# A change to a kernel

A Trainium2 kernel in Tile. Each change is traced through the code before it is run; then its result is given, and at the end why.

## The inputs

From the reference program:

~~~python
D_MODEL = 2048
BATCH = 1
SEQ = 256
DEPTH = 1
DEC_BATCH = 8
DEC_SEQ = 16
PAST_LEN = 128
CHUNK = 64
D_POOL = D_MODEL
POOL_WINDOWS = (2, 4, 8, 16)
N_POOL_GROUPS = len(POOL_WINDOWS)
POOL_GROUP = D_POOL // N_POOL_GROUPS
POOL_KEEP = max(POOL_WINDOWS) - 1
D_INNER = 2 * D_MODEL
SSD_HEAD_DIM = 64
SSD_HEADS = D_INNER // SSD_HEAD_DIM
SSD_GROUPS = 8
HEADS_PER_GROUP = SSD_HEADS // SSD_GROUPS
D_STATE = 128
CONV_W = 4
D_CONV = D_INNER + 2 * SSD_GROUPS * D_STATE
SSD_CHUNK = CHUNK
NORM_GROUP = D_INNER // SSD_GROUPS
D_FF = 4 * D_MODEL
N_BRANCH = 2
OFF_POOL = 0
OFF_Z = OFF_POOL + D_POOL
OFF_XBC = OFF_Z + D_INNER
OFF_DT = OFF_XBC + D_CONV
OFF_GATE = OFF_DT + SSD_HEADS
IN_COLS = OFF_GATE + N_BRANCH * D_MODEL
EPS = 1e-6
kernel_name = 'hybrid_pool_ssd_stream_step'
_drawn_inputs = setup_inputs
def setup_inputs(seed: int = 0) -> dict:
    key = jax.random.key(seed)
    ks = jax.random.split(key, 24)
    f32 = jnp.float32
    nrm = lambda k, shape, s: jax.random.normal(k, shape, f32) * s
    dt0 = jnp.exp(jax.random.uniform(ks[9], (DEPTH, SSD_HEADS), f32, math.log(1e-3), math.log(1e-1)))
    return {
        'x_prompt': nrm(ks[0], (BATCH, SEQ, D_MODEL), 1.0),
        'x_sample': nrm(ks[1], (DEC_BATCH, DEC_SEQ, D_MODEL), 1.0),
        'state_pool': nrm(ks[2], (DEPTH, DEC_BATCH, POOL_KEEP, D_POOL), 1.0),
        'state_conv': nrm(ks[3], (DEPTH, DEC_BATCH, CONV_W - 1, D_CONV), 1.0),
        'state_ssm': nrm(ks[4], (DEPTH, DEC_BATCH, SSD_HEADS, SSD_HEAD_DIM, D_STATE), 0.1),
        'w_in': nrm(ks[5], (DEPTH, D_MODEL, IN_COLS), D_MODEL ** -0.5),
        'pool_w': nrm(ks[6], (DEPTH, N_POOL_GROUPS, POOL_GROUP, POOL_GROUP), POOL_GROUP ** -0.5),
        'pool_scale': 1.0 + nrm(ks[7], (DEPTH, D_POOL), 0.1),
        'conv_w': nrm(ks[8], (DEPTH, CONV_W, D_CONV), CONV_W ** -0.5),
        'conv_b': nrm(ks[10], (DEPTH, D_CONV), 0.01),
        'dt_bias': dt0 + jnp.log(-jnp.expm1(-dt0)),
        'a_log': jnp.log(jax.random.uniform(ks[11], (DEPTH, SSD_HEADS), f32, 1.0, 16.0)),
        'd_skip': 1.0 + nrm(ks[12], (DEPTH, SSD_HEADS), 0.1),
        'ssd_norm': 1.0 + nrm(ks[13], (DEPTH, D_INNER), 0.1),
        'w_pool_proj': nrm(ks[14], (DEPTH, D_POOL, D_MODEL), D_POOL ** -0.5),
        'w_ssd_proj': nrm(ks[15], (DEPTH, D_INNER, D_MODEL), D_INNER ** -0.5),
        'w_out': nrm(ks[16], (DEPTH, D_MODEL, D_MODEL), D_MODEL ** -0.5),
        'g_mix_pre': 1.0 + nrm(ks[17], (DEPTH, D_MODEL), 0.1),
        'g_mix_post': 1.0 + nrm(ks[18], (DEPTH, D_MODEL), 0.1),
        'w_up': nrm(ks[19], (DEPTH, D_MODEL, D_FF), D_MODEL ** -0.5),
        'w_down': nrm(ks[20], (DEPTH, D_FF, D_MODEL), D_FF ** -0.5),
        'g_mlp_pre': 1.0 + nrm(ks[21], (DEPTH, D_MODEL), 0.1),
        'g_mlp_post': 1.0 + nrm(ks[22], (DEPTH, D_MODEL), 0.1),
    }
def setup_inputs(seed=0):
    import zlib
    import numpy as np
    out = dict(_drawn_inputs(seed))
    spreads = {}
    factors = {'conv_b': 3.425}
    for name, (base, spread) in spreads.items():
        noise = np.random.default_rng([zlib.crc32(name.encode()), seed]).standard_normal(out[name].shape)
        drawn = base * np.exp(spread * noise) if base else spread * noise
        out[name] = __import__('jax').numpy.asarray(drawn.astype(out[name].dtype))
    for name, factor in factors.items():
        out[name] = (out[name] * factor).astype(out[name].dtype)
    return out
~~~

## The kernel

This version passes the check below. Parts that the changes do not touch are left out, as marked.

~~~python
from contextlib import ExitStack, contextmanager, nullcontext
import concourse.bass as bass
import concourse.tile as tile
from concourse import mybir
F32 = mybir.dt.float32
F32R = mybir.dt.float32r
I32 = mybir.dt.int32
AF = mybir.ActivationFunctionType
ALU = mybir.AluOpType
PSUM = bass.MemoryType.PSUM
DRAM = bass.MemoryType.DRAM
P = 128
T = 384
TP = 256
NB = 8
TS_ = 16
DM = 2048
KD = DM // P
G = 8
NH = 64
EPS = 1e-6
WINDOWS = (2, 4, 8, 16)
MAGIC = 1597463007.0
NWARM = 6
C_IDENT, C_ONES, C_MASK, C_CM, C_BM = 0, 128, 256, 768, 1024
C_RC, C_SCAN, C_END = 1032, 1096, 1504
V_GPRE, V_GMLP, V_PSC, V_CW, V_CB, V_NRM, V_DSK, V_DTB, V_ALOG, V_PAR, V_END = 0, 16, 32, 48, 240, 288, 320, 352, 353, 354, 384
def build(ctx, tc, io):
    nc = tc.nc
    v, s, te, gp, sy = nc.vector, nc.scalar, nc.tensor, nc.gpsimd, nc.sync
    consts = ctx.enter_context(tc.tile_pool(name="consts", bufs=1))
    wpool = ctx.enter_context(tc.tile_pool(name="wpool", bufs=3))
    psm = ctx.enter_context(tc.tile_pool(name="psm", bufs=2, space=PSUM))
    pss = ctx.enter_context(tc.tile_pool(name="pss", bufs=6, space=PSUM))
    dram = ctx.enter_context(tc.tile_pool(name="dram", bufs=1, space=DRAM))
    cst = consts.tile([P, C_END], F32, name="cst")
    onesr = consts.tile([P, P], F32R, name="onesr")
    vec = consts.tile([P, V_END], F32, name="vec")
    ident = cst[:, C_IDENT : C_IDENT + P]
    ones = cst[:, C_ONES : C_ONES + P]
    def mmtile(name):
        return psm.tile([P, 512], F32, tag="mm", name=name)
    def sstile(name):
        return pss.tile([P, 512], F32, tag="ss", name=name)
    def behind(ins):
        return nullcontext() if ins is None else tc.issue_after(ins.ins)
    cut = [None, None]
    def wfetch(src, name):
        w = wpool.tile([P, 1024], F32, tag="w", name=f"w_{name}")
        sy.dma_start(w, src)
        return w, name
    def wsplit(f):
        w, name = f
        h = wpool.tile([P, 1024], F32R, tag="wh", name=f"wh_{name}")
        l = wpool.tile([P, 1024], F32R, tag="wl", name=f"wl_{name}")
        cut[0] = s.activation(h, w, AF.Copy)
        cut[1] = v.tensor_tensor(l, w, h.bitcast(F32), ALU.subtract)
        return h, l
    def dve_later():
        return behind(cut[1])
    @contextmanager
    def later():
        with behind(cut[0]), behind(cut[1]):
            yield
    def wload(src, name):
        return wsplit(wfetch(src, name))
    def woven(a):
        return a.rearrange("p (a n) -> p n a", a=2)
    def pairs(a):
        return a.rearrange("p (n a) -> p n a", a=2)
    def even_odd(a):
        return a.rearrange("p (n a) -> p a n", a=2)
    def halves(a):
        return a.rearrange("p (a n) -> p a n", a=2)
    def mm3w(out, wh, wl, xh, xl, first, last):
        return mm3(pairs(out), wh, wl, woven(xh), woven(xl), first, last)
    def mm3(out, wh, wl, xh, xl, first, last, **how):
        te.matmul(out, wh, xh, start=first, stop=False, **how)
        te.matmul(out, wh, xl, start=False, stop=False, **how)
        return te.matmul(out, wl, xh, start=False, stop=last, **how)
    last = [None]
    bank = [mmtile]
    chain = [False]
    def half(o, q, wl_, rhs):
        h, l = wl_
        with behind(last[0] if chain[0] else None):
            for k in range(8):
                i = q * 8 + k
                c = slice(k * P, k * P + P)
                ins = mm3w(o, h[:, c], l[:, c], rhs[i][0], rhs[i][1], i == 0, i == len(rhs) - 1)
        last[0] = ins
    queue, ready = [], []
    def take(src, name):
        if not queue and not ready:
            return wload(src, name)
        while queue and len(ready) < 3:
            ready.append((queue[0][1], wload(*queue.pop(0))))
        got, hl = ready.pop(0)
        assert got == name, (got, name)
        return hl
    steps = []
    def tick():
        for todo in steps:
            todo.pop(0)()
        steps[:] = [todo for todo in steps if todo]
    def proj(units, rhs, name, hook=None):
        o = bank[0](f"pj_{name}")[:, :T]
        for q, src in enumerate(units):
            half(o, q, take(src, f"{name}_{q}"), rhs)
            if hook:
                hook()
            tick()
        return o
    def moving(o, units, lhs, tail, done, pool=None, own=0, hook=None, mid=None, held=None):
        nk = 2 * len(units)
        n = len(units)
        def mm(b, wh, wl, k, k2):
            t = slice(b * P, b * P + P)
            c = slice(k2 * 512, k2 * 512 + 512)
            mh, ml = lhs[k][0][:, t], lhs[k][1][:, t]
            out, vh, vl = pairs(o[b]), woven(wh[:, c]), woven(wl[:, c])
            te.matmul(out, mh, vh, start=k == 0 and b != held, stop=False, skip_group_check=b == held)
            te.matmul(out, mh, vl, start=False, stop=False, skip_group_check=b == held)
            last[0] = te.matmul(out, ml, vh, start=False, stop=k == nk - 1, skip_group_check=b == held)
# ... lines 125 to 133 left out
        for kp in range(n - own, n):
            f, name = wfetch(*units[kp])
            h = pool.tile([P, 1024], F32R, name=f"eh_{name}")
            l = pool.tile([P, 1024], F32R, name=f"el_{name}")
# ... lines 138 to 148 left out
    def three(name):
        return [sstile(f"{name}_{b}") for b in range(3)]
    def newton(y, a, hm):
        v.tensor_scalar(y.bitcast(I32), hm.bitcast(I32), -0.5, MAGIC - 2.0**22 - 2.0**30, ALU.mult, ALU.add)
        for _ in range(3):
            v.tensor_tensor(a, y, y, ALU.mult)
            v.tensor_tensor(a, a, hm, ALU.mult)
            v.scalar_tensor_tensor(out=y, in0=a, scalar=1.5, in1=y, op0=ALU.add, op1=ALU.mult)
        return y
    def norm_bc(pool, sumsq, n, name, after=None):
        h = pool.tile([P, T], F32R, tag="nr", name=f"nh_{name}", bufs=2)
        l = pool.tile([P, T], F32R, tag="nr", name=f"nl_{name}", bufs=2)
# ... lines 161 to 168 left out
        a = pool.tile([P, T], F32, tag="nr", name=f"na_{name}", bufs=2)
        y = pool.tile([P, T], F32, tag="nr", name=f"ny_{name}", bufs=2)
        return newton(y, a, hm)
    a_scr = [dram.tile([P, T], F32, name=f"a_scr{i}") for i in range(32)]
    ma_scr = [dram.tile([P, T], F32, name=f"ma_scr{i}") for i in range(KD)]
    gb_scr = [dram.tile([P, T], F32, name=f"gb_scr{i}") for i in range(KD)]
    t_scr = [dram.tile([T, P], F32, name=f"t_scr{i}") for i in range(40)]
    d_scr = dram.tile([P, NH], F32, name="d_scr")
    cum_scr = dram.tile([NH, T], F32, name="cum_scr")
    dec_scr = dram.tile([NH, NB], F32, name="dec_scr")
    win = io["w_in"]
    def in_units(i):
        return [win[i - 5, 0], win[i - 5, 1]]
    main = ExitStack()
    small = main.enter_context(tc.tile_pool(name="small", bufs=1, side="right"))
    xgp = main.enter_context(tc.tile_pool(name="xgp", bufs=1, side="right"))
    rstd = small.tile([P, T], F32, name="rstd")
    yx = small.tile([P, 56], F32, name="yx")[:, :3]
    xg, xr = [], []
    pha = ExitStack()
    pa = pha.enter_context(tc.tile_pool(name="pha", bufs=2, reuse_waits="tile"))
    warm = pa.tile([P, 512], mybir.dt.bfloat16, name="warm", bufs=1)
    XW = T + 512
    x0 = pa.tile([P, 928], F32, name="x0g", bufs=1)[:, : KD + XW]
# ... lines 193 to 202 left out
    def xload(k, n):
        x = pa.tile([P, n, XW], F32, name=f"xw{k}", bufs=1)
        for j in range(n):
            for c in (slice(0, cuts[1]), slice(cuts[1], XW)) if k == 1 else (slice(0, XW),):
                sy.dma_start(x[:, j, c], io["xw"][k + j][:, c])
            xr.append(x[:, j, :T])
        eu[k] = x[:, 0, T:] if n == 1 else x[:, :, T:]
    def tload(b):
        x = pa.tile([P, DM], F32, name=f"xt{b}", bufs=1)
        sy.dma_start(x, io["x_tok"][b])
        xs3.append(x)
# ... lines 214 to 225 left out
    def xsplit(k):
        x = xr[k]
        h = xgp.tile([P, T], F32R, name=f"xgh{k}")
        l = xgp.tile([P, T], F32R, name=f"xgl{k}")
        g1 = x0[:, k : k + 1]
        s.activation(h, x, AF.Copy, scale=g1)
        xg.append((h, l))
        return v.scalar_tensor_tensor(
            out=l, in0=x, scalar=g1, in1=h.bitcast(F32), op0=ALU.mult, op1=ALU.subtract
        )
    early = [sstile(f"pj_p{n}")[:, :T] for n in range(4)]
    turn, low = [None], [None]
    def esplit(k):
        w = eu[k]
        n = 1 if k < 4 else 2
        h = wpool.tile([P, 1024], F32R, tag="wh", name=f"wh_e{k}")[:, : n * 512]
        l = wpool.tile([P, 1024], F32R, tag="wl", name=f"wl_e{k}")[:, : n * 512]
# ... lines 243 to 272 left out
    sx, hx, ax = (pa.tile([P, 3], F32, name=f"{n}x", bufs=1) for n in ("s", "h", "a"))
    def square(b, ins):
        with behind(ins):
            s.activation(xs3[b], xs3[b], AF.Square, accum_out=sx[:, b : b + 1])
# ... lines 277 to 293 left out
    dgh = pa.tile([P, 3, P], F32R, name="dgh", bufs=1)
    dgl = pa.tile([P, 3, P], F32R, name="dgl", bufs=1)
# ... lines 296 to 308 left out
    tok = small.tile([P, 11, NH], F32, name="tok")
    decb = small.tile([P, NH, NB], F32, name="decb")
    with tc.tile_pool(name="phc", bufs=1, reuse_waits="tile") as pc, tc.tile_pool(name="phc2", bufs=2, reuse_waits="tile") as pc2:
        pst = pc.tile([P, KD, NB, 15], F32, name="pst")
        gp.dma_start(pst, io["state_pool"])
        bufs = []
        for i in range(2):
            b = pc.tile([P, 640], F32, name=f"pbuf{i}")[:, :519]
            gp.memset(b[:, :15], 0.0)
            bufs.append(b)
        A = [
            (pc.tile([P, T], F32R, name=f"ah{n}"), pc.tile([P, T], F32R, name=f"al{n}")) for n in range(KD)
        ]
        dd = [[None] * 4 for _ in range(4)]
        def pool_tile(gi, k4):
# ... lines 324 to 338 left out
            stg = pc2.tile([P, 9, 15], F32, tag="stg", name=f"pstg{k}")
            s.copy(stg[:, 0, :], bf[:, 256:271])
            s.copy(stg[:, 1:, :], sv[:, :, 16:])
            gp.dma_start(io["new_pool"][k], stg)
            def rest():
                pool_rest(gi, k4, bf)
            return rest
        def pool_rest(gi, k4, bf):
# ... lines 347 to 351 left out
            while sh < w:
                nx = pc2.tile([P, 519], F32, tag="win", name=f"win{k}_{sh}")
                lo = 2 * sh - 1
                v.tensor_tensor(nx[:, lo:], cur[:, lo:], cur[:, lo - sh : 519 - sh], ALU.add)
                cur, sh = nx, sh * 2
            d = pc2.tile([P, T], F32, tag="d", name=f"d{k}")
            v.scalar_tensor_tensor(
                out=d[:, :TP], in0=cur[:, 15:271], scalar=1.0 / w, in1=pv, op0=ALU.mult, op1=ALU.subtract
            )
            v.scalar_tensor_tensor(
                out=d[:, TP:].rearrange("p (b t) -> p b t", b=NB),
                in0=cur[:, 271:].rearrange("p (b t) -> p b t", b=NB)[:, :, 15:],
                scalar=1.0 / w,
# ... lines 365 to 367 left out
            )
            rc = cst[:, C_RC + gi * 16 : C_RC + gi * 16 + 16]
            v.tensor_tensor(d[:, :16], cur[:, 15:31], rc, ALU.mult)
            v.tensor_tensor(d[:, :16], d[:, :16], pv[:, :16], ALU.subtract)
            h = pc.tile([P, T], F32R, tag=f"dh{k4}", name=f"dh{k}", bufs=1)
            l = pc.tile([P, T], F32R, tag=f"dl{k4}", name=f"dl{k}", bufs=1)
# ... lines 374 to 376 left out
        def pool_map(gi, after=None):
            for hf in range(2):
                h, l = wload(io["pool_w"][gi, hf], f"pw{gi}_{hf}")
                for n2 in range(2):
                    n = gi * 4 + hf * 2 + n2
                    o = sstile(f"pw{n}")[:, :T]
                    with behind(after):
                        for k in range(4):
                            c = slice((n2 * 4 + k) * P, (n2 * 4 + k + 1) * P)
                            mm3w(o, h[:, c], l[:, c], dd[gi][k][0], dd[gi][k][1], k == 0, k == 3)
                    ah, al = (halves(a) for a in A[n])
                    sc = vec[:, V_PSC + n : V_PSC + n + 1]
                    s.activation(ah, even_odd(o), AF.Copy, scale=sc)
                    v.scalar_tensor_tensor(
                        out=al, in0=even_odd(o), scalar=sc, in1=ah.bitcast(F32), op0=ALU.mult, op1=ALU.subtract
                    )
        def gate_a(i):
            ps = proj([io["w_ga"][i, q] for q in range(2)], xg, f"ga{i}")
            sg = pc2.tile([P, T], F32, tag="sg", name=f"sg{i}", bufs=5)
            v.tensor_tensor(halves(sg), even_odd(ps), halves(rstd), ALU.mult)
            s.activation(sg, sg, AF.Sigmoid)
            return sg
        def pool_out(i, sg):
            ps = proj([io["w_pp"][i, q] for q in range(2)], A, f"pp{i}")
            v.tensor_tensor(halves(sg), even_odd(ps), halves(sg), ALU.mult)
            gp.dma_start(ma_scr[i], sg)
        def dt_phase(pb):
            ps = mmtile("pj_dt")[:, :T]
            for q in range(2):
                w = wpool.tile([P, 1024], F32, tag="w", name=f"w_dt{q}")
                hl = wpool.tile([P, 8, 2, NH], F32R, tag="wh", name=f"wh_dt{q}")
# ... lines 408 to 415 left out
            n64 = lambda nm: pb.tile([NH, T], F32, name=nm)
            dtb = vec[:NH, V_DTB : V_DTB + 1]
            alog = vec[:NH, V_ALOG : V_ALOG + 1]
            raw, ab, e, t1, t2, q = (n64(x) for x in ("raw", "ab", "e", "t1", "t2", "q"))
            nA = pb.tile([NH, 1], F32, name="nA")
            with behind(s.copy(halves(raw), even_odd(ps[NH:]))):
                s.activation(nA, alog, AF.Exp)
            v.tensor_tensor(halves(raw), even_odd(ps[:NH]), halves(raw), ALU.add)
            v.tensor_tensor(raw, raw, rstd[:NH], ALU.mult)
            s.activation(ab, raw, AF.Abs, bias=dtb)
# ... lines 426 to 438 left out
            v.tensor_scalar(dta, dt, nA, -1.0, ALU.mult, ALU.mult)
            v.tensor_tensor_scan(cum, cst[:NH, C_SCAN : C_SCAN + T], dta, 0.0, ALU.mult, ALU.add)
            sy.dma_start(cum_scr, cum)
            nb = n64("nb")
            tot = pb.tile([NH, 1], F32, name="tot")
            v.tensor_tensor(tot, cum[:, 127:128], cum[:, 255:256], ALU.add)
            v.tensor_scalar(nb[:, :P], cum[:, :P], cum[:, 127:128], None, ALU.subtract)
            v.tensor_scalar(we[:, :P], cum[:, :P], tot, -1.0, ALU.subtract, ALU.mult)
            v.tensor_scalar(we[:, P:TP], cum[:, P:TP], cum[:, 255:256], -1.0, ALU.subtract, ALU.mult)
            cs = cum[:, TP:].rearrange("h (b t) -> h b t", b=NB)
            last = cs[:, :, TS_ - 1 : TS_]
            v.tensor_tensor(
                we[:, TP:].rearrange("h (b t) -> h b t", b=NB), last.to_broadcast([NH, NB, TS_]), cs, ALU.subtract
            )
            s.activation(we, we, AF.Exp)
            v.tensor_tensor(dtw, dt, we, ALU.mult)
            s.activation(nb[:, TP:], cum[:, TP:], AF.Exp)
            dec = pb.tile([NH, NB], F32, name="dec")
            s.activation(dec, last.squeeze(2), AF.Exp)
            sy.dma_start(dec_scr, dec)
            sy.dma_start(decb, dec_scr.partition_broadcast(P))
            srcs = [cum[:, i * P : i * P + P] for i in range(3)] + [dt[:, i * P : i * P + P] for i in range(3)]
            srcs += [dtw[:, i * P : i * P + P] for i in range(3)] + [nb[:, :P], nb[:, TP:]]
            return srcs
        def dt_turn(srcs):
            for r in range(2):
                part = srcs[r * 8 : r * 8 + 8]
                o = sstile(f"tk{r}")
                for i, a in enumerate(part):
                    te.transpose(o[:, i * NH : i * NH + NH], a, ident[:NH, :NH])
                v.tensor_copy(
                    tok[:, r * 8 : r * 8 + len(part), :].rearrange("p a h -> p (a h)"), o[:, : len(part) * NH]
                )
        waiting = []
        for gi in range(4):
            for k4 in range(4):
                rest = pool_tile(gi, k4)
                if gi == 1 and k4 < 2:
                    waiting.append(rest)
                else:
                    rest()
                if gi and k4 == (gi == 1):
                    if gi == 1:
                        bank[0] = sstile
                        sg = []
                        for i in range(4):
                            sg.append(gate_a(i))
                            if waiting:
                                with later():
# ... lines 488 to 492 left out
        for nb in range(4):
# ... lines 494 to 499 left out
    def gate_b(i, pool, tag, hook=None):
        ps = proj([io["w_gb"][i, q] for q in range(2)], xg, f"gb{i}", hook)
        t = pool.tile([P, T], F32, tag=tag, name=f"gbt{i}")
        with later():
            v.tensor_tensor(halves(t), even_odd(ps), halves(rstd), ALU.mult)
            s.activation(t, t, AF.Sigmoid)
        gp.dma_start(gb_scr[i], t)
    with tc.tile_pool(name="phd", bufs=2, reuse_waits="tile") as pd, tc.tile_pool(
        name="phd1", bufs=1, reuse_waits="tile"
    ) as pd1:
        cst_ = pd1.tile([P, 48, 9, 3], F32, name="cstate")
        gp.dma_start(cst_, io["state_conv"])
        cbuf = []
        for i in range(3):
            b = pd1.tile([P, 24, 19], F32, name=f"cbuf{i}")
            gp.memset(b[:, 0, :3], 0.0)
            cbuf.append(b)
        seg = lambda a: a.rearrange("p (b t) -> p b t", b=24)
        ncv = [0]
        def conv_in(ui, c, hook=None):
# ... lines 520 to 522 left out
            with later():
                for a in range(2):
                    c12 = slice(a * 12, a * 12 + 12)
                    v.tensor_tensor(
                        b[:, c12, 3:],
# ... lines 528 to 531 left out
            with later() if 3 < ncv[0] <= 6 else nullcontext():
                s.copy(b[:, 16:, :3], cst_[:, c, 1:])
            s.copy(b[:, 1:16, :3], b[:, 0:15, 16:])
            s.copy(cst_[:, c], b[:, 15:, 16:])
            return b
        silu = [None]
        def taps(b, c, tag, nb):
            a = pd.tile([P, T], F32, tag="cacc", name=f"cacc{c}")
            w = lambda j: vec[:, V_CW + c * 4 + j : V_CW + c * 4 + j + 1]
            s.activation(seg(a), b[:, :, 0:16], AF.Copy, scale=w(0))
            for j in range(1, 4):
                v.scalar_tensor_tensor(
                    out=seg(a), in0=b[:, :, j : j + 16], scalar=w(j), in1=seg(a), op0=ALU.mult, op1=ALU.add
                )
            o = pd.tile([P, T], F32, tag=tag, name=f"xs{c}", bufs=nb)
            silu[0] = s.activation(o, a, AF.Silu, bias=vec[:, V_CB + c : V_CB + c + 1])
            return o
        def conv(ui, c, tag, nb, hook=None):
            return taps(conv_in(ui, c, hook), c, tag, nb)
        def doubled(o, src):
            for q in range(2):
                gp.dma_start(o[q::2], src.rearrange("(l t) n -> t l n", l=2))
        tokd = pd.tile([P, 2, NH], F32, name="tokd", bufs=1)
        gp.dma_start(d_scr, tok[:, 8])
        doubled(tokd, d_scr)
        def turned(src, i, o, od):
            xb, scr = [], t_scr[i]
            def turn():
                xb.append(pd.tile([P, T], F32, tag="xb", name=f"xb{i}"))
                v.transpose(xb[0], src)
            def spread():
                for q in range(4):
                    p32 = slice(q * 32, q * 32 + 32)
                    gp.dma_start(
                        scr[:, p32].rearrange("(j a) b -> a j b", a=32),
                        xb[0][p32].rearrange("p (j b) -> p j b", b=32),
                    )
            wait = [lambda: None] if i < 32 else []
            nb = o.shape[1]
            def fetch():
                gp.dma_start(o, scr[: nb * P].rearrange("(b t) n -> t b n", b=nb))
                doubled(od, scr[TP:])
            steps.append(wait + [turn, spread, fetch])
        def xturned(D, g, j):
            S = D.p[j // 2]
            if j % 2 == 0:
                S.xT = pd.tile([P, 2, 3, P], F32, tag="xT", name=f"xT{S.nm}", bufs=1)
                S.xD = pd.tile([P, 2, 2, P], F32, tag="xD", name=f"xD{S.nm}", bufs=1)
            turned(D.xs[j], g * 4 + j, S.xT[:, j % 2], S.xD[:, :, j % 2])
        def lump(fn):
            with behind(last[0]):
                last[0] = fn()
        class Pair:
            pass
        def pload(S):
            S.hs = pd.tile([P, NB, 2 * P], F32, tag="hs", name=f"hs{S.nm}")
            gp.dma_start(S.hs, io["ssm"][S.qd])
        def cload(S):
            S.cbcs = []
            for q in range(2):
                cbc = pd.tile([P, 2, T], F32, tag="cbc", name=f"cbc{S.nm}_{q}")
                s.dma_start(cbc, cum_scr[S.h0 + q * 2 : S.h0 + q * 2 + 2, :].partition_broadcast(P))
                S.cbcs.append(cbc)
        def t_cb(D):
            D.cb = sstile(f"cb{D.g}")
            for sb, t0, c0, n in ((0, 0, 0, 256), (1, P, 256, P), (2, TP, T, P)):
                i = te.matmul(
                    D.cb[:, c0 : c0 + n], D.BT[:, sb * P : sb * P + P], D.CT[:, t0 : t0 + n], start=True, stop=True
                )
            return i
        def t_yi(S):
            S.yi = S.py[:, 256:]
            for c in range(4):
                for r in range(2):
                    i = te.matmul(
                        S.yi[c * 32 : c * 32 + 32, :],
                        S.D.Cm[:, r, c * 32 : c * 32 + 32],
                        S.hs[:, 2 * c + r, :],
                        start=r == 0,
                        stop=r == 1,
                    )
            return i
        def t_yT(S):
            S.Ys = []
            for q in range(2):
                Y = sstile(f"Y{S.nm}_{q}")
                i = te.transpose(Y[:, TP:T], S.yis[:, q], ident)
                S.Ys.append(Y)
            return i
        def t_Y(S):
            for q, Y in enumerate(S.Ys):
                for sb, e0, c0, n in ((0, 0, 0, TP), (1, TP, P, P), (2, T, TP, P)):
                    for c in range(4):
                        i = te.matmul(
                            Y[c * 32 : c * 32 + 32, c0 : c0 + n],
                            S.xdt[:, q, sb, c * 32 : c * 32 + 32],
                            S.E[:, q * 2 + c // 2, e0 : e0 + n],
                            start=False,
                            stop=sb > 0,
                            skip_group_check=True,
                        )
            return i
        def t_pp(S, py):
            S.pp = py[:, :256]
            for b in range(2):
                for bl, xl in ((0, 0), (0, 1), (1, 0)):
                    i = te.matmul(
                        pairs(S.pp),
                        S.D.Bhl[:, bl, b, :],
                        S.xhl[:, xl, :, b, :].rearrange("p j n -> p n j"),
                        start=b + bl + xl == 0,
                        stop=b + bl == 2,
                        skip_group_check=True,
                    )
            return i
        def bside(D):
            D.Bhl = pd.tile([P, 2, 2, P], F32R, tag="Bhl", name=f"Bhl{D.g}", bufs=1)
            D.Bd = pd.tile([P, 2, 2, P], F32R, tag="Bd", name=f"Bd{D.g}", bufs=1)
            sign = vec[:, V_PAR + 1 : V_PAR + 2]
            with dve_later():
                s.activation(D.Bhl[:, 0], D.Bt, AF.Copy)
                v.tensor_tensor(D.Bhl[:, 1], D.Bt, D.Bhl[:, 0].bitcast(F32), ALU.subtract)
                s.activation(D.Bd[:, 0], D.BD, AF.Copy, scale=sign)
                v.scalar_tensor_tensor(
                    out=D.Bd[:, 1], in0=D.BD, scalar=sign, in1=D.Bd[:, 0].bitcast(F32), op0=ALU.mult, op1=ALU.subtract
                )
        def cside(D):
            D.Cm = pd.tile([P, 2, P], F32, tag="Cm", name=f"Cm{D.g}", bufs=1)
            v.tensor_tensor(
                D.Cm,
                D.CT[:, TP:].unsqueeze(1).to_broadcast([P, 2, P]),
                cst[:, C_CM : C_CM + 256].rearrange("p (a t) -> p a t", a=2),
                ALU.mult,
            )
        def mside(D):
            D.cbm = pd.tile([P, 512], F32, tag="cbm", name=f"cbm{D.g}", bufs=1)
            v.tensor_tensor(D.cbm, D.cb, cst[:, C_MASK : C_MASK + 512], ALU.mult)
        def yside(S):
            S.yis = pd.tile([P, 2, P], F32, tag="yis", name=f"yis{S.nm}", bufs=1)
            S.ready = v.tensor_tensor(
                S.yis.rearrange("p j (h q) -> p (j h) q", h=2),
                S.yi.rearrange("p (h q) -> p h q", h=4),
                tok[:, 10, S.h0 : S.h0 + 4].unsqueeze(2).to_broadcast([P, 4, 64]),
                ALU.mult,
            )
        def xside(S):
            S.xdt = pd.tile([P, 2, 3, P], F32, tag="xdt", name=f"xdt{S.nm}", bufs=1)
            for q in range(2):
                tv = S.xT[:, q].rearrange("p b (h q) -> p b h q", h=2)
                for o, i, nb in ((S.xdt, 3, 3), (S.xT, 6, 2)):
                    done = v.tensor_tensor(
                        o[:, q, :nb].rearrange("p b (h q) -> p b h q", h=2),
                        tv[:, :nb],
                        tok[:, i : i + nb, S.h0 + q * 2 : S.h0 + q * 2 + 2].unsqueeze(3).to_broadcast([P, nb, 2, 64]),
                        ALU.mult,
                    )
# ... lines 688 to 692 left out
        def hside(S):
            S.xhl = pd.tile([P, 2, 2, 2, P], F32R, tag="xhl", name=f"xhl{S.nm}", bufs=1)
            S.split = s.activation(S.xhl[:, 0], S.xT[:, :, :2], AF.Copy)
            v.tensor_tensor(S.xhl[:, 1], S.xT[:, :, :2], S.xhl[:, 0].bitcast(F32), ALU.subtract)
            S.xd = pd.tile([P, 2, 2, P], F32R, tag="xd", name=f"xd{S.nm}", bufs=1)
            with behind(S.split):
                s.activation(S.xd, S.xD, AF.Copy)
            v.scalar_tensor_tensor(
                out=S.xd,
                in0=S.xD,
                scalar=vec[:, V_PAR : V_PAR + 1],
                in1=S.xd.bitcast(F32),
                op0=ALU.mult,
                op1=ALU.subtract,
            )
        def eside(S, q):
            if q == 0:
                S.E = pd.tile([P, 4, 512], F32, tag="E", name=f"E{S.nm}", bufs=1)
            for hh in (q * 2, q * 2 + 1):
                ch = S.cbcs[q][:, hh % 2]
                for row, t0, e0 in ((0, 0, 0), (9, P, P), (1, P, TP), (2, TP, T)):
                    s.activation(
                        S.E[:, hh, e0 : e0 + P],
                        ch[:, t0 : t0 + P],
                        AF.Relu,
                        bias=tok[:, row, S.h0 + hh : S.h0 + hh + 1],
                        scale=-1.0,
                    )
        def expside(S):
            s.activation(S.E, S.E, AF.Exp, scale=-1.0)
        def fside(S, h2):
            Eq = S.E[:, h2 * 2 : h2 * 2 + 2]
            with dve_later():
                v.tensor_tensor(Eq, Eq, S.D.cbm.unsqueeze(1).to_broadcast([P, 2, 512]), ALU.mult)
        def dside(S):
            hv = S.hs.rearrange("p b (h q) -> p b h q", h=4)
            dv = decb[:, S.h0 : S.h0 + 4, :].rearrange("p h b -> p b h").unsqueeze(3)
            with dve_later():
                v.tensor_tensor(hv, hv, dv.to_broadcast([P, NB, 4, 64]), ALU.mult)
        def state(S):
            def t_su():
                su = [sstile(f"su{S.nm}_{q}") for q in range(4)]
                for l in range(2):
                    for part in range(2):
                        for q in range(4):
                            t = slice(q * 32, q * 32 + 32)
                            i = te.matmul(
                                pairs(su[q][:, l * 256 : l * 256 + 256]),
                                S.D.Bd[t, part, l],
                                S.xd[t, l].rearrange("p j n -> p n j"),
                                start=part == 0,
                                stop=part == 1,
                            )
                for q in range(4):
                    hr = S.hs[:, q::4].rearrange("p h (a n) -> p h a n", a=2)
                    v.tensor_tensor(hr, hr, su[q].rearrange("p (h n a) -> p h a n", h=2, a=2), ALU.add)
                return i
            lump(t_su)
            gp.dma_start(io["new_ssm_s"][S.qd], S.hs)
        def final(S):
            D, g = S.D, S.g
            pe = pd.tile([P, 2, P], F32, tag="pe", name=f"pe{S.nm}", bufs=1)
            s.copy(pe, even_odd(S.pp))
            s.dma_start(io["new_ssm_p"][S.qd], pe.rearrange("p j n -> p (j n)"))
            if S.jp == 0:
                D.ssum = pd.tile([P, T], F32, tag="ssum", name=f"ssum{g}", bufs=1)
            for q, j in enumerate(S.js):
                x, z = D.xs[j], D.zs[j]
                v.scalar_tensor_tensor(
                    out=x,
                    in0=x,
                    scalar=vec[:, V_DSK + g * 4 + j : V_DSK + g * 4 + j + 1],
                    in1=S.Ys[q][:, :T],
                    op0=ALU.mult,
                    op1=ALU.add,
                )
                v.tensor_tensor(z, z, x, ALU.mult)
                if j == 0:
                    s.activation(D.ssum, z, AF.Square)
                else:
                    qs = pd.tile([P, T], F32, tag="ysq", name=f"ysq{g}_{j}")
                    s.activation(qs, z, AF.Square)
                    gp.tensor_tensor(D.ssum, D.ssum, qs, ALU.add)
        def finish(D):
            bc = norm_bc(pd, D.ssum, 512, f"g{D.g}", last[0])
            for j in range(4):
                i = D.g * 4 + j
                z = D.zs[j]
                v.scalar_tensor_tensor(
                    out=z, in0=z, scalar=vec[:, V_NRM + i : V_NRM + i + 1], in1=bc, op0=ALU.mult, op1=ALU.mult
                )
                gp.dma_start(a_scr[i], z)
        def pair(D, jp):
            S = Pair()
            S.D, S.g, S.jp, S.js = D, D.g, jp, (jp * 2, jp * 2 + 1)
            S.nm, S.qd = f"{D.g}_{jp}", D.g * 2 + jp
            S.h0 = S.qd * 4
            return S
        chain[0] = True
        for g in range(G):
            cs = [g * 4, 32 + g, g * 4 + 1, 40 + g, g * 4 + 2, g * 4 + 3]
            names = [f"x{c}" for c in cs] + [f"z{g}_{j}" for j in range(4)]
            queue.extend((in_units(17 + g * 10 + i)[q], f"{nm}_{q}") for i, nm in enumerate(names) for q in range(2))
        queue.extend((io["w_gb"][i, q], f"gb{i}_{q}") for i in range(KD) for q in range(2))
        queue.extend((io["w_ssd"][i, q], f"sp{i}_{q}") for i in range(KD) for q in range(4))
        queue.extend((io["w_out"][nb, kp], f"wo{nb}_{kp}") for nb in range(4) for kp in range(8 if nb < 3 else 3))
        prev = None
        for g in range(G + 1):
            if g == G:
                S = prev.p[1]
# ... lines 803 to 809 left out
                    [lambda: fside(S, 0), lambda: fside(S, 1)],
                    [],
                ]
                def between():
                    with later():
                        for fn in work.pop(0):
                            fn()
                for i in range(4):
                    gate_b(i, pd, "cacc", between)
                py = mmtile("pp_last")
                lump(lambda: t_pp(prev.p[1], py))
                lump(lambda: t_yT(prev.p[1]))
                lump(lambda: t_Y(prev.p[1]))
                state(prev.p[1])
                final(prev.p[1])
                for i in range(4, 8):
                    gate_b(i, pd, "cacc")
                finish(prev)
                break
            u0 = 17 + g * 10
            D = Pair()
            D.g = g
            D.p = [pair(D, jp) for jp in range(2)]
            D.xs, D.zs = [], []
            b0 = conv_in(u0, g * 4)
            def first():
                D.xs.append(taps(b0, g * 4, "xs", 6))
            seen = []
            def first_behind():
                seen.append(1)
                if len(seen) == 2:
                    with later():
                        first()
                    xturned(D, g, 0)
            if g:
                first()
                xside(prev.p[1])
                hside(prev.p[1])
                xturned(D, g, 0)
                eside(prev.p[1], 0)
            D.BT = conv(u0 + 1, 32 + g, "BT", 2, None if g else first_behind)
            D.Bt = pd.tile([P, 2, P], F32, tag="Bt", name=f"Bt{g}", bufs=1)
            D.BD = pd.tile([P, 2, P], F32, tag="BD", name=f"BD{g}", bufs=1)
            turned(D.BT, 32 + g, D.Bt, D.BD)
            if g:
                eside(prev.p[1], 1)
                expside(prev.p[1])
            cload(D.p[0])
            D.xs.append(conv(u0 + 2, g * 4 + 1, "xs", 6))
            xturned(D, g, 1)
            pload(D.p[0])
            if g:
                dside(prev.p[1])
                fside(prev.p[1], 0)
            D.CT = conv(u0 + 3, 40 + g, "CT", 2)
            D.done = silu[0]
            if g:
                fside(prev.p[1], 1)
            cside(D)
            b2 = conv_in(u0 + 4, g * 4 + 2)
            S = D.p[0]
            S.py = mmtile(f"py{S.nm}")
            if g:
                lump(lambda: t_pp(prev.p[1], S.py))
            lump(lambda: t_cb(D))
            if g:
                lump(lambda: t_yT(prev.p[1]))
                lump(lambda: t_Y(prev.p[1]))
            lump(lambda: t_yi(S))
            mside(D)
            yside(S)
            if g:
                state(prev.p[1])
                final(prev.p[1])
            D.xs.append(taps(b2, g * 4 + 2, "xs", 6))
            with nullcontext() if g else behind(S.ready):
                xside(S)
                hside(S)
            xturned(D, g, 2)
            D.xs.append(conv(u0 + 5, g * 4 + 3, "xs", 6))
            xturned(D, g, 3)
            with nullcontext() if g else behind(D.done):
                eside(S, 0)
            def zproj(j):
                ps = proj(in_units(u0 + 6 + j), xg, f"z{g}_{j}")
                z = pd.tile([P, T], F32, tag="zs", name=f"zs{g}_{j}", bufs=8)
                with later():
                    v.tensor_tensor(halves(z), even_odd(ps), halves(rstd), ALU.mult)
                    s.activation(z, z, AF.Silu)
                D.zs.append(z)
            zproj(0)
            with nullcontext() if g else behind(S.split):
# ... lines 902 to 907 left out
            zproj(1)
            pload(D.p[1])
            fside(S, 0)
            fside(S, 1)
            zproj(2)
            if g:
                finish(prev)
            zproj(3)
            S1 = D.p[1]
            S1.py = mmtile(f"py{S1.nm}")
            lump(lambda: t_pp(S, S1.py))
            lump(lambda: t_yT(S))
            lump(lambda: t_Y(S))
            lump(lambda: t_yi(S1))
            yside(S1)
            state(S)
            final(S)
            prev = D
        gp.dma_start(io["new_conv"], cst_)
    ms_ = []
    mpool = ExitStack()
    with ExitStack() as phe:
        pe1 = phe.enter_context(tc.tile_pool(name="phe", bufs=1, reuse_waits="tile"))
        pe2 = phe.enter_context(tc.tile_pool(name="phe2", bufs=4, reuse_waits="tile"))
        pe4 = phe.enter_context(tc.tile_pool(name="phe4", bufs=2, reuse_waits="tile"))
        ab = []
        def aload():
            for i in (len(ab), len(ab) + 1):
                a = pe2.tile([P, T], F32, tag="ar", name=f"ar{i}")
                sy.dma_start(a, a_scr[i])
                h = pe1.tile([P, T], F32R, name=f"abh{i}")
                l = pe1.tile([P, T], F32R, name=f"abl{i}")
                with later():
                    s.activation(h, a, AF.Copy)
                    v.tensor_tensor(l, a, h.bitcast(F32), ALU.subtract)
                ab.append((h, l))
        for i in range(8, KD):
            gate_b(i, pe4, "gbt", aload)
        chain[0] = False
        main.close()
        mp = mpool.enter_context(tc.tile_pool(name="mp", bufs=1, side="right", reuse_waits="tile"))
        for i in range(KD):
            ma, gb = (mp.tile([P, T], F32, tag=f"{n}r", name=f"{n}r{i}", bufs=2) for n in ("ma", "gb"))
            gp.dma_start(ma, ma_scr[i])
            gp.dma_start(gb, gb_scr[i])
            ps = proj([io["w_ssd"][i, q] for q in range(4)], ab, f"sp{i}")
            h = mp.tile([P, T], F32R, name=f"mh{i}")
            l = mp.tile([P, T], F32R, name=f"ml{i}")
            v.tensor_tensor(halves(gb), even_odd(ps), halves(gb), ALU.mult)
            v.tensor_tensor(ma, ma, gb, ALU.add)
            s.activation(h, ma, AF.Copy)
            v.tensor_tensor(l, ma, h.bitcast(F32), ALU.subtract)
            ms_.append((h, l))
    res = ctx.enter_context(tc.tile_pool(name="res", bufs=1, reuse_waits="tile"))
    x1 = res.tile([P, 3, DM], F32, name="x1")
    r2 = res.tile([P, T], F32, name="r2")
    root = [None, None]
    def postnorm(pool, st, b, name, doubled=False):
        pre, ms, rt, y = (pool.tile([P, 1], F32, tag=f"n{i}", name=f"n{i}_{name}{b}", bufs=3) for i in range(4))
# ... lines 967 to 978 left out
        return y
    blk = lambda i: slice(i * 512, i * 512 + 512)
    for b in range(3):
        sy.dma_start(x1[:, b, :], io["x_tok"][b])
    NE = 4
    pg0 = ctx.enter_context(tc.tile_pool(name="pg0", bufs=1, reuse_waits="tile"))
    xs2 = []
    def xtiles(pool, n):
        for _ in range(n):
            k = len(xs2)
            xs2.append((pool.tile([P, T], F32R, name=f"x1h{k}"), pool.tile([P, T], F32R, name=f"x1l{k}")))
    xtiles(pg0, NE)
    with tc.tile_pool(name="phf", bufs=1, side="right", reuse_waits="tile") as pf, tc.tile_pool(
        name="phf2", bufs=2, side="right", reuse_waits="tile"
    ) as pf2:
        hm = pf.tile([P, 3, DM], F32, name="hm")
        st = pf.tile([P, 3, 4], F32, name="st1")
        st2 = pf.tile([P, 3, 4], F32, name="st2")
        phk = ExitStack()
        pk = phk.enter_context(tc.tile_pool(name="phk", bufs=1, reuse_waits="tile"))
        ys = [None] * 3
        ca, cd = [None], [None]
        def act(fn):
            with behind(ca[0]):
                ca[0] = fn()
        def dve(fn):
            with behind(cd[0]):
                cd[0] = fn()
        def residual(b, i):
            xb = x1[:, b, blk(i)]
            dve(
                lambda: v.scalar_tensor_tensor(
                    out=xb, in0=hm[:, b, blk(i)], scalar=ys[b], in1=xb, op0=ALU.mult, op1=ALU.add
                )
            )
        def square(b, i):
            q = pf2.tile([P, 512], F32, tag="q", name=f"q2_{b}_{i}", bufs=1)
            act(lambda: s.activation(q, x1[:, b, blk(i)], AF.Square, accum_out=st2[:, b, i : i + 1]))
        A, L = [], []
        def turn(o, blocks, ks):
            with behind(last[0]):
                j = 0
                for k in ks:
                    for b in blocks:
                        i = te.transpose(o[:, j * P : j * P + P], x1[:, b, k * P : k * P + P], ident)
                        j += 1
            last[0] = i
        def early_turn():
            j = len(A)
            A.append(sstile(f"trm{j}"))
            turn(A[j], (0, 1), (2 * j, 2 * j + 1))
        def late_turn():
            i = len(L)
            L.append(sstile(f"trl{i}"))
            turn(L[i], (2,), range(4 * i, 4 * i + 4))
        def part(k, late):
            i = k % 4 if late else k % 2
            o = L[k // 4] if late else A[k // 2]
            t = slice(P, 192) if late else slice(0, P)
            n = P if late else TP
            g1 = vec[:, V_GMLP + k : V_GMLP + k + 1]
            h, l = (halves(a)[:, :, t] for a in xs2[k])
            return halves(o[:, i * n : i * n + n]), h, l, g1
        def hi(ks, late):
            for k in ks:
                src, h, l, g1 = part(k, late)
                act(lambda: s.activation(h, src, AF.Copy, scale=g1))
        def lo(ks, late):
            for k in ks:
                src, h, l, g1 = part(k, late)
                dve(
                    lambda: v.scalar_tensor_tensor(
                        out=l, in0=src, scalar=g1, in1=h.bitcast(F32), op0=ALU.mult, op1=ALU.subtract
                    )
                )
        def first_turns():
            early_turn()
            early_turn()
            hi(range(4), False)
            lo(range(4), False)
        for nb in range(4):
            gpo = pf2.tile([P, 512], F32, tag="gpo", name=f"gpo{nb}", bufs=1)
# ... lines 1061 to 1063 left out
            def scaled(b, nb, o, gpo):
                return v.tensor_tensor(hm[:, b, blk(nb)], o[b], gpo, ALU.mult)
            def done(b):
                q = pf2.tile([P, 512], F32, tag="q", name=f"q1_{nb}_{b}", bufs=1)
# ... lines 1068 to 1097 left out
        pga = ctx.enter_context(tc.tile_pool(name="pga", bufs=1, reuse_waits="tile"))
# ... lines 1099 to 1103 left out
        def weft(a, t):
            return halves(a)[:, :, t].rearrange("p a n -> p n a")
        def prod(ns, ks, t=slice(0, 192)):
            with behind(last[0]):
                for k in ks:
# ... lines 1109 to 1139 left out
        def chained(src, name):
            w, _ = wfetch(src, name)
            h = wpool.tile([P, 1024], F32R, tag="wh", name=f"wh_{name}")
            l = wpool.tile([P, 1024], F32R, tag="wl", name=f"wl_{name}")
            act(lambda: s.activation(h, w, AF.Copy))
            dve(lambda: v.tensor_tensor(l, w, h.bitcast(F32), ALU.subtract))
            return h, l
# ... lines 1147 to 1190 left out
        dgh = pf.tile([P, 3, P], F32R, name="dgh2")
        dgl = pf.tile([P, 3, P], F32R, name="dgl2")
# ... lines 1193 to 1209 left out
    with tc.tile_pool(name="phg", bufs=1, reuse_waits="tile") as pg, tc.tile_pool(
        name="phg2", bufs=2, reuse_waits="tile"
    ) as pg2:
        hacc = pg.tile([P, 3, DM], F32, name="hacc")
        gpo = pg.tile([P, DM], F32, name="gpo2")
        gp.dma_start(gpo, io["g_mlp_post"].partition_broadcast(P))
        s.activation(gpo, gpo, AF.Copy, scale=-0.5)
        st3 = pg.tile([P, 3, 4], F32, name="st3")
        pg.tile([P, 112], F32, name="pad_e")
        NC = 8
        for c8 in range(NC):
            hh = []
            for f8 in range(8):
                f = c8 * 8 + f8
                ps = ups[f] if f < 3 else proj([io["w_up"][f, 0], io["w_up"][f, 1]], xs2, f"up{f}")
                t = pg2.tile([P, T], F32, tag="t", name=f"ht{f}")
# ... lines 1226 to 1230 left out
                h = pg2.tile([P, T], F32R, tag=f"hh{f8}", name=f"hh{f}", bufs=1)
                l = pg2.tile([P, T], F32R, tag=f"hl{f8}", name=f"hl{f}", bufs=1)
# ... lines 1233 to 1235 left out
            for nb in range(4):
# ... lines 1237 to 1241 left out
                def done(b):
# ... lines 1243 to 1252 left out
                    q = pg2.tile([P, 512], F32, tag="q3", name=f"q3_{nb}_{b}")
# ... lines 1254 to 1257 left out
                    if b == 0:
                        pg.tile([P, 128], F32, name="pad_z")
                    z3 = pg.tile([P, 512], F32, name=f"z3_{b}")
# ... lines 1261 to 1285 left out
    same = (i[:, None] // TS_) == (i[None, :] // TS_)
# ... lines 1287 to 1302 left out
def _tiles(np, w, cols):
    kt = w.shape[0] // P
    return np.stack([w[:, c : c + P].reshape(kt // 8, 8, P, P).transpose(0, 2, 1, 3).reshape(kt // 8, P, 1024) for c in cols])
def _moving(np, w):
    r, c = w.shape
    return np.ascontiguousarray(
        w.reshape(r // 256, 2, P, c // 512, 256, 2).transpose(3, 0, 2, 1, 5, 4)
    ).reshape(c // 512, r // 256, P, 1024)
def kernel(**inputs):
# ... lines 1312 to 1323 left out
    vec = np.zeros((P, V_END), np.float32)
# ... lines 1325 to 1373 left out
    io = {k: nc.dram_tensor(k, x.shape, F32, kind="ExternalInput").ap() for k, x in d.items()}
    for k, shp in outs.items():
        io[k] = nc.dram_tensor(k, shp, F32, kind="ExternalOutput").ap()
# ... lines 1377 to 1395 left out
~~~

## The check

Each version is built for the chip and then run in the instruction-level simulator with its race detector on. The run must end, and the outputs must be finite and agree with the reference within bounds. A version can fail by a data race, a semaphore race, a deadlock, NaN or inf, wrong values, a read of memory that it has not written, or a refusal by the build. The simulator fills memory that was never written with NaN and refuses most reads of bytes that still belong to an earlier tile. Tile gives a tile its slot at its first write; tiles of one tag take their slots in the order in which the code first writes them, while other ready work may be reordered; a deadlock over slots is found when the kernel is built.

## Change 1, to the kernel above

~~~diff
--- before.py
+++ after.py
@@ -469,6 +469,10 @@
                 v.tensor_copy(
                     tok[:, r * 8 : r * 8 + len(part), :].rearrange("p a h -> p (a h)"), o[:, : len(part) * NH]
                 )
+                if r == 0:
+                    turned_ = o.rearrange("p (a h) -> p a h", a=8)[:, 1:8:3]
+                    for lo, hi in ((0, 64), (64, 0)):
+                        v.tensor_copy(tok[lo : lo + 64, 1:8:3, :], turned_[hi : hi + 64])
         waiting = []
         for gi in range(4):
             for k4 in range(4):
@@ -569,7 +573,9 @@
             wait = [lambda: None] if i < 32 else []
             nb = o.shape[1]
             def fetch():
-                gp.dma_start(o, scr[: nb * P].rearrange("(b t) n -> t b n", b=nb))
+                gp.dma_start(o[:, 0:nb:2], scr[: nb * P].rearrange("(b t) n -> t b n", b=nb)[:, 0:nb:2])
+                gp.dma_start(o[:64, 1], scr[P + 64 : TP])
+                gp.dma_start(o[64:, 1], scr[P : P + 64])
                 doubled(od, scr[TP:])
             steps.append(wait + [turn, spread, fetch])
         def xturned(D, g, j):
@@ -618,18 +624,38 @@
                 i = te.transpose(Y[:, TP:T], S.yis[:, q], ident)
                 S.Ys.append(Y)
             return i
-        def t_Y(S):
-            for q, Y in enumerate(S.Ys):
-                for sb, e0, c0, n in ((0, 0, 0, TP), (1, TP, P, P), (2, T, TP, P)):
-                    for c in range(4):
+        fence = small.tile([P, 1], F32, name="fence")
+        sync = mybir.DependencyInfo(mybir.DependencyClass.Sync, mybir.DependencyReason.DATA)
+        def t_Y(S, ph):
+            if ph == 0:
+                S.half = []
+            else:
+                f = s.copy(fence, vec[:, :1])
+                for d in S.half:
+                    tc.add_manual_dep(f.ins, d.ins.name, sync, reason="first halves of both banks")
+            for sb, parts in enumerate(
+                (
+                    ((0, 0, TP, 0), (1, 64, 192, 64)),
+                    ((1, TP, P, P), (0, TP + 64, 64, 192)),
+                    ((0, T, 64, TP), (1, T + 64, 64, TP + 64)),
+                )
+            ):
+                for half, e0, n, c0 in parts:
+                    q = half ^ ph
+                    r = slice(half * 64, half * 64 + 64)
+                    for h in range(2):
                         i = te.matmul(
-                            Y[c * 32 : c * 32 + 32, c0 : c0 + n],
-                            S.xdt[:, q, sb, c * 32 : c * 32 + 32],
-                            S.E[:, q * 2 + c // 2, e0 : e0 + n],
+                            S.Ys[q][h * 64 : h * 64 + 64, c0 : c0 + n],
+                            S.xdt[r, q, sb, h * 64 : h * 64 + 64],
+                            S.E[r, q * 2 + h, e0 : e0 + n],
                             start=False,
                             stop=sb > 0,
                             skip_group_check=True,
                         )
+                        if ph == 0:
+                            S.half.append(i)
+                        else:
+                            tc.add_manual_dep(i.ins, f.ins.name, sync, reason="second halves of both banks")
             return i
         def t_pp(S, py):
             S.pp = py[:, :256]
@@ -665,7 +691,12 @@
             )
         def mside(D):
             D.cbm = pd.tile([P, 512], F32, tag="cbm", name=f"cbm{D.g}", bufs=1)
-            v.tensor_tensor(D.cbm, D.cb, cst[:, C_MASK : C_MASK + 512], ALU.mult)
+            mask = cst[:, C_MASK : C_MASK + 512]
+            v.tensor_tensor(D.cbm, D.cb, mask, ALU.mult)
+            for lo, hi in ((0, 64), (64, 0)):
+                v.tensor_tensor(
+                    D.cbm[lo : lo + 64, TP:T], D.cb[hi : hi + 64, TP:T], mask[hi : hi + 64, TP:T], ALU.mult
+                )
         def yside(S):
             S.yis = pd.tile([P, 2, P], F32, tag="yis", name=f"yis{S.nm}", bufs=1)
             S.ready = v.tensor_tensor(
@@ -819,8 +850,9 @@
                 py = mmtile("pp_last")
                 lump(lambda: t_pp(prev.p[1], py))
                 lump(lambda: t_yT(prev.p[1]))
-                lump(lambda: t_Y(prev.p[1]))
+                lump(lambda: t_Y(prev.p[1], 0))
                 state(prev.p[1])
+                lump(lambda: t_Y(prev.p[1], 1))
                 final(prev.p[1])
                 for i in range(4, 8):
                     gate_b(i, pd, "cacc")
@@ -874,8 +906,10 @@
             lump(lambda: t_cb(D))
             if g:
                 lump(lambda: t_yT(prev.p[1]))
-                lump(lambda: t_Y(prev.p[1]))
+                lump(lambda: t_Y(prev.p[1], 0))
             lump(lambda: t_yi(S))
+            if g:
+                lump(lambda: t_Y(prev.p[1], 1))
             mside(D)
             yside(S)
             if g:
@@ -917,8 +951,9 @@
             S1.py = mmtile(f"py{S1.nm}")
             lump(lambda: t_pp(S, S1.py))
             lump(lambda: t_yT(S))
-            lump(lambda: t_Y(S))
+            lump(lambda: t_Y(S, 0))
             lump(lambda: t_yi(S1))
+            lump(lambda: t_Y(S, 1))
             yside(S1)
             state(S)
             final(S)
~~~

### Trace

1. The diff, hunk by hunk.
- `dt_turn`: two VectorE copies from PSUM tile `tk0` rewrite `tok` rows 1, 4, 7 with partition halves swapped.
- `fetch`: the load of `o` (`S.xT[:, j % 2]` or `D.Bt`) becomes three GpSimd DMAs plus `doubled`; block 1 is half-swapped.
- `t_Y(S, ph)`: K=64, M=64 matmuls into `S.Ys[q]` (tag `ss`), a new `[P, 1]` tile `fence`, manual Sync edges.
- `mside`: two more VectorE `tensor_tensor` on `D.cbm[:, TP:T]`, halves swapped.
- Three call sites: `t_Y` splits into phases 0 and 1 around `state` or `t_yi`.

2. `tok` swap. `srcs` holds cum in rows 0–2, dt in 3–5, dtw in 6–8, so `1:8:3` picks block 1 (tokens 128–255) of each. `turned_` is `[P, 3, 64]` of the 512 columns that eight transposes write. Trip (0, 64): `tok[0:64]` takes `turned_[64:128]`; trip (64, 0) the reverse. Partition p of those rows now holds token 128 + (p + 64) mod 128. The source is PSUM, the one SBUF operand is the output, and the write follows the full copy into the same `tok` bytes, which Tile orders. Rows 8, 9, 10 are untouched.

3. `fetch`. For x, nb = 3: `0:3:2` loads blocks 0 and 2. For `D.Bt`, nb = 2: `0:2:2` loads block 0. `scr[192:256]` goes to partitions 0–63 of block 1 and `scr[128:192]` to 64–127, the same permutation as step 2. All destination bytes are written once, and all rows of `scr` come from `spread`.

4. Readers of block 1. `xside` multiplies `S.xT` blocks by `tok[:, 3:6]` and `tok[:, 6:8]`: swapped x meets swapped dt and dtw. `t_pp` contracts `Bhl[:, bl, b, :]` with `xhl[:, xl, :, b, :]` over partitions; both are permuted alike, so the sum keeps its terms. `eside` row 1 takes `bias=tok[:, 1, …]` for E columns 256–383, giving swapped source tokens; `ch` is a partition broadcast. Lines 688–692 of `xside` are left out.

5. Coverage in `t_Y`. E columns 0–255 are block 0 sources against targets 0–255, columns 256–383 block 1 sources against targets 128–255, columns 384–511 the sample block.
- sb 0: half 0 (tokens 0–63) covers targets 0–255; half 1 (64–127) reads E 64–255 into Y 64–255.
- sb 1: half 1 (now tokens 128–191) reads E 256–383 into Y 128–255; half 0 (192–255) reads E 320–383 into Y 192–255.
- sb 2: half 0 reads E 384–447 into Y 256–319; half 1 reads 448–511 into Y 320–383.
The skipped blocks are those that causal and same-sequence masking zero; `_consts` is partly left out. With `q = half ^ ph`, phase 0 gives (half 0, q 0) and (half 1, q 1), phase 1 the other two. The head index `q * 2 + h` matches the old `q * 2 + c // 2`.

6. Written-bits. Does `start=False` add or overwrite correctly? The Trainium skill, "PSUM — Partial Sum Buffer", states that a first matmul clears the bank's bits on the quadrants written, that an fp32 transpose sets its own bits, and that later matmuls add where set and overwrite where clear. `t_yT` writes `Y[:, TP:T]` on all 128 partitions.
- Bank q 0: phase 0 overwrites 0–255, adds on 192–255 and 256–319; phase 1 adds on 64–255, 128–255, 320–383.
- Bank q 1: phase 0 overwrites 64–255, adds on 128–255 and 320–383; phase 1 writes 0–255, overwriting 0–63 and adding on 64–255, then adds on 192–255 and 256–319.
The mixed write resolves per column. Between phases, `t_yi` writes an `mm` tile and `t_su` other `ss` tiles, so no `start=True` reaches a Y bank. All 384 columns that `final` reads are written.

7. Row tiles and the fence. In one phase each bank receives one row tile: rows 0–63 into one bank, rows 64–127 into the other. Across phases the row tile changes. `f` waits on all 12 phase-0 matmuls and every phase-1 matmul waits on `f`, both with `sync`; the first argument is the waiter, as `reason` and the trace order indicate. `fence` is only written, each time by ScalarE from `vec[:, :1]`.

8. A cycle through `f`? `f` needs phase 0, which needs `S.E`, `S.xdt` and the `t_yT` transposes, all traced earlier. `lump` adds edges only to earlier matmuls. Slots of `ss`: `cb` + two Y + four `su` is seven names for six slots, but `mside` reads `D.cb` without needing `su`, and frees it. In the last group two Y and four `su` fill six; `su` is freed by VectorE adds that do not need phase 1. No cycle appears.

9. `mside` values. Trip (0, 64) writes `D.cbm[0:64, 256:384]` from `D.cb[64:128]` and `mask[64:128]`. `D.cb` columns 256–383 come from `D.BT[:, 128:256]`, which is unswapped, so the swap here matches E in `fside`. The two inputs start on the same partition, and only `mask` is in SBUF.

10. Is an output at partition 0 with inputs at 64 legal? The Trainium skill, "VectorE: DVE Perf Modes", states that the back end compares start partitions of the SBUF inputs and refuses a difference, and its hold model counts input and output quadrants separately. One SBUF input leaves nothing to compare, and no instruction with two SBUF inputs in different quadrants arises. The unchanged `s.copy(halves(raw), even_odd(ps[NH:]))` makes a 64-to-0 move on ScalarE; for a 64-partition move on VectorE the skill gives no limit beyond the above, so some doubt stays.

11. Neighbours on TensorE. Phase 0 follows `t_yT`, whose full-array transposes write the same banks, and the 64-row tiles then alternate between two banks. The old code used full-height matmuls there. A transpose spans all rows and shares rows with either half, so it is not a disjoint row tile running alongside; the Trainium skill, "TensorE: Matmul & The Clock Gate", states that matmuls start and end in program order. Operand starts agree: `lhsT` and `rhs` both take `r`, the output starts at 0 or 64.

12. Weighing. The permutation is applied to all five places that carry block 1 sources, the sums cover each needed block once, and no fault follows from the printed lines. The riskiest new access is the phase-1 write into a bank from the other row tile, closed by `tc.add_manual_dep(i.ins, f.ins.name, sync, …)`. Remaining doubts are the partition-shifted VectorE writes at build and the transpose-to-half-tile neighbour in the race detector. The forecast is a pass.

Verdict before the run: it passes the check (chance of passing: 77 in 100).

### Result

The version passed the check.

## Why change 1 passed

A near version failed with a data race:

~~~text
PsumBankConflict: PSUM bank conflict (core 0): PE WRITE(Y0_0_1_4998) and the earlier PE WRITE(Y0_0_1_4998) both use PSUM bank 2, partitions 0-31, and nothing orders them: the earlier instruction is PE instruction #3063 and engine PE is only synchronized with PE instructions through #2996. PSUM collision: two Tensor Engine matmuls from different row tiles (stationary operands at SBUF partitions 64 and 0, tiling mode 64x64) write the same PSUM bank quadrant (partitions 0-63 and 0-63) without ordering. The PE array runs different row tiles of one tiling mode concurrently; on trn2 this is NRT error 1004 (PSUM_COLLISION) at 4 or more fp32 columns per matmul and silently wrong sums at 1-2 columns. [cut]
~~~

From that version to this one:

~~~diff
--- before.py
+++ after.py
@@ -625,5 +625,13 @@
                 S.Ys.append(Y)
             return i
+        fence = small.tile([P, 1], F32, name="fence")
+        sync = mybir.DependencyInfo(mybir.DependencyClass.Sync, mybir.DependencyReason.DATA)
         def t_Y(S, ph):
+            if ph == 0:
+                S.half = []
+            else:
+                f = s.copy(fence, vec[:, :1])
+                for d in S.half:
+                    tc.add_manual_dep(f.ins, d.ins.name, sync, reason="first halves of both banks")
             for sb, parts in enumerate(
                 (
@@ -645,4 +653,8 @@
                             skip_group_check=True,
                         )
+                        if ph == 0:
+                            S.half.append(i)
+                        else:
+                            tc.add_manual_dep(i.ins, f.ins.name, sync, reason="second halves of both banks")
             return i
         def t_pp(S, py):
~~~

The new `t_Y` replaces full-height matmuls with K=64 ones, so each bank `S.Ys[q]` is written from two row tiles. With `q = half ^ ph`, `Ys[1]` takes `S.xdt[64:128]` in phase 0 and `S.xdt[0:64]` in phase 1; `Ys[0]` takes them the other way round.

The Trainium skill, "PSUM — Partial Sum Buffer", gives the rule: different row tiles must not reach one bank at the same time, and software has to synchronize them. The message agrees. Queue order through `lump` does not suffice.

The near version lacked the fence. Its message names `Y0_0_1`, which is `S.Ys[1]` of pair `0_0`, stationary operands at partitions 64 and 0, output partitions 0-63. That is likely a phase-0 `half` 1, `h` 0 matmul against the phase-1 `half` 0, `h` 0 matmul.

This version collects the 12 phase-0 matmuls (3 × 2 × 2) in `S.half`. `tc.add_manual_dep(f.ins, d.ins.name, sync, …)` makes the ScalarE copy `f` wait for them, and `tc.add_manual_dep(i.ins, f.ins.name, sync, …)` makes each phase-1 matmul wait for `f`. Within a phase, `q = half ^ ph` gives each bank one row tile. The original `t_Y` contracted over all 128 partitions and had no row tiles to separate. A chip run: not run.

The trace in hindsight. Step 7 decided it, and step 12 named the fence edge.

Step 8 may be incomplete in "`cb` + two Y + four `su` is seven names": `bank[0] = sstile` also puts `proj` tiles on tag `ss`, unless left-out lines reset it.

Step 12 does not list its "all five places": the swap is written in six, `tok` rows 1, 4, 7, `S.xT`, `D.Bt`, `D.cbm`.

Step 4 could not read the left-out `xside` lines, step 5 rested on `_consts`, step 7 inferred the argument order.

The pass settles the slot cycle, the partition-shifted VectorE writes at build and the transpose neighbour in the detector, nothing on the chip.

To carry over. When a change splits a matmul's contraction into partition halves, list for each PSUM bank the start partition of every stationary operand, and check that a wait (here from Sync edges through the ScalarE copy `f`, since a Sync edge straight between two matmuls adds no wait) or an explicit drain, not queue order, stands wherever that start changes within one bank quadrant between matmuls of one tiling mode.
